# A change to a kernel

A Trainium2 kernel in Tile. Each change is traced through the code before it is run; then its result is given, and at the end why.

## The inputs

From the reference program:

~~~python
D_MODEL = 2048
BATCH = 1
SEQ = 512
DEPTH = 1
CHUNK = 64
LEFT_CHUNKS = 8
BAND = LEFT_CHUNKS + 1
N_HEADS = 16
HEAD_DIM = 64
ATTN_WIDTH = N_HEADS * HEAD_DIM
MAX_REL = 128
POOL_WINDOWS = (2, 4, 8, 16)
N_POOL_GROUPS = len(POOL_WINDOWS)
POOL_WIDTH = D_MODEL // 2
POOL_GROUP = POOL_WIDTH // N_POOL_GROUPS
IN_WIDTH = 3 * ATTN_WIDTH + POOL_WIDTH + 2 * D_MODEL
D_FF = ((8 * D_MODEL + 3 * 256 - 1) // (3 * 256)) * 256
EPS = 1e-6
NEG_INF = -1e30
kernel_name = "hybrid_chunk_attn_pool_gated_block"
_drawn_inputs = setup_inputs
def setup_inputs(seed: int = 0) -> dict:
    key = jax.random.key(seed)
    ks = jax.random.split(key, 16)
    f32 = jnp.float32
    def nrm(k, shape, fan_in):
        return jax.random.normal(k, shape, f32) * (fan_in ** -0.5)
    def gain(k, shape):
        return 1.0 + 0.02 * jax.random.normal(k, shape, f32)
    return {
        "x": jax.random.normal(ks[0], (BATCH, SEQ, D_MODEL), f32),
        "norm_mix": gain(ks[1], (DEPTH, D_MODEL)),
        "w_in": nrm(ks[2], (DEPTH, D_MODEL, IN_WIDTH), D_MODEL),
        "rel_bias": 0.1 * jax.random.normal(ks[3], (DEPTH, N_HEADS, 2 * MAX_REL + 1), f32),
        "pool_w": nrm(ks[4], (DEPTH, N_POOL_GROUPS, POOL_GROUP, POOL_GROUP), POOL_GROUP),
        "pool_scale": gain(ks[5], (DEPTH, POOL_WIDTH)),
        "w_branch_a": nrm(ks[6], (DEPTH, ATTN_WIDTH, D_MODEL), ATTN_WIDTH),
        "w_branch_b": nrm(ks[7], (DEPTH, POOL_WIDTH, D_MODEL), POOL_WIDTH),
        "w_out": nrm(ks[8], (DEPTH, D_MODEL, D_MODEL), D_MODEL),
        "norm_ffn": gain(ks[9], (DEPTH, D_MODEL)),
        "w_gate_up": nrm(ks[10], (DEPTH, D_MODEL, 2 * D_FF), D_MODEL),
        "w_down": nrm(ks[11], (DEPTH, D_FF, D_MODEL), D_FF),
        "norm_final": gain(ks[12], (D_MODEL,)),
    }
def setup_inputs(seed=0):
    import zlib
    import numpy as np
    out = dict(_drawn_inputs(seed))
    spreads = {}
    factors = {'norm_mix': 5.199,
     'rel_bias': 8.0,
     'pool_scale': 5.705,
     'norm_ffn': 14.193,
     'norm_final': 8.448}
    for name, (base, spread) in spreads.items():
        noise = np.random.default_rng([zlib.crc32(name.encode()), seed]).standard_normal(out[name].shape)
        drawn = base * np.exp(spread * noise) if base else spread * noise
        out[name] = __import__('jax').numpy.asarray(drawn.astype(out[name].dtype))
    for name, factor in factors.items():
        out[name] = (out[name] * factor).astype(out[name].dtype)
    return out
~~~

## The kernel

This version passes the check below. Parts that the changes do not touch are left out, as marked.

~~~python
import math
from collections import deque
from contextlib import ExitStack
import concourse.bass as bass
import concourse.tile as tile
from concourse import mybir
from concourse._compat import with_exitstack
from concourse.masks import make_identity
F32 = mybir.dt.float32
F32R = mybir.dt.float32r
AF = mybir.ActivationFunctionType
ALU = mybir.AluOpType
AX = mybir.AxisListType
P = 128
EPS = 1e-6
NEG_INF = -1e30
MAX_REL = 128
WINDOWS = (2, 4, 8, 16)
N_SLOTS = 31
N_SLOTS_B = 16
KU = 4
CU = 256
AHEAD = 3
SPLIT = 3
FIRST_CUTS = (2, 2, 4, 4, 4)
WARM = 7
PRODUCTS = ("P1", "P5", "P6", "P3", "P7", "P2", "P4")
NP = len(PRODUCTS)
NPAIR = 4
N_RAW2 = 6
N_C = 6
LOAD_AHEAD = 7
PAD_CONST, PAD_CONST1, PAD_SLOTS, PAD_RIGHT = 88, 64, 80, 120
T_BY_DMA = False
@with_exitstack
def hybrid_block_kernel(
    ctx: ExitStack,
    tc: tile.TileContext,
    x: bass.AP,
    norm_mix: bass.AP,
    w_in: bass.AP,
    rel_bias: bass.AP,
# ... lines 43 to 52 left out
):
    nc = tc.nc
    _, S, D = x.shape
    NT = S // P
    KD = D // P
    H = rel_bias.shape[1]
    AW = w_branch_a.shape[1]
    DH = AW // H
    KA = AW // P
    PWID = w_branch_b.shape[1]
    KB = PWID // P
    F = w_down.shape[1]
    KF = F // P
    assert S == 512 and DH == 64
    x = x[0]
    w_in, w_out, w_gate_up, w_down = w_in[0], w_out[0], w_gate_up[0], w_down[0]
    w_branch_a, w_branch_b, pool_w = w_branch_a[0], w_branch_b[0], pool_w[0]
    out = out[0]
    const = ctx.enter_context(tc.tile_pool(name="const", bufs=1))
    const.tile([P, PAD_CONST], F32, name="pad")
    stage = ctx.enter_context(tc.tile_pool(name="stage", bufs=1))
    early = ctx.enter_context(ExitStack())
    const1 = early.enter_context(tc.tile_pool(name="const1", bufs=1))
    const1.tile([P, PAD_CONST1], F32, name="pad1")
    slots = early.enter_context(tc.tile_pool(name="slots", bufs=N_SLOTS))
    xtiles = ctx.enter_context(ExitStack())
    padr = ctx.enter_context(tc.tile_pool(name="padr", bufs=1, side="right"))
    padr.tile([P, PAD_RIGHT], F32, name="pad2")
    xhl = xtiles.enter_context(tc.tile_pool(name="xhl", bufs=2 * KD, side="right"))
    early_ps = ctx.enter_context(ExitStack())
    psum = early_ps.enter_context(tc.tile_pool(name="psum", bufs=1, space=bass.MemoryType.PSUM))
    ctx.enter_context(tc.manual_schedule())
    serial = [0]
    def slot(dt=F32, name="t", pool=None):
        serial[0] += 1
        if pool is not None:
            return pool.tile([P, 512], dt, tag="b", name=f"{name}_{serial[0]}")
        return slots.tile([P, 512], dt, tag="t", name=f"{name}_{serial[0]}")
    def bank(kind):
        serial[0] += 1
        return psum.tile([P, 512], F32, tag=kind, name=f"ps{kind}_{serial[0]}", bufs=3 if kind == "d" else 5)
    mm = nc.tensor.matmul
    units = []
    def rows(w, r0, nk, c0, ncol):
        return w[r0:r0 + nk * P, c0:c0 + ncol].rearrange("(k p) c -> p k c", p=P)
    def add_panel(w, nk, c0, r0=0, cuts=None):
        k = 0
        for n in cuts or [KU] * (nk // KU):
            units.append((rows(w, r0 + k * P, n, c0, CU), n))
            k += n
        assert k == nk
    state = {"load": 0, "hi": 0, "lo": 0, "use": 0}
    raw_t, hi_t, lo_t, behind = {}, {}, {}, []
    def staged(kind, i, dt=F32R):
        return stage.tile([P, KU * CU], dt, tag=kind, name=f"{kind}{i}", bufs=AHEAD if kind == "raw" else SPLIT)
    def ku(t, nk):
        return t[:, :nk * CU].rearrange("p (k c) -> p k c", c=CU)
    def load_to(n):
        while state["load"] < min(n, len(units)):
            i = state["load"]
            ap, nk = units[i]
            raw_t[i] = staged("raw", i, F32)
            nc.sync.dma_start(ku(raw_t[i], nk), ap)
            state["load"] += 1
    def hi_to(n):
        while state["hi"] < min(n, len(units)):
            i = state["hi"]
            m = units[i][1] * CU
            load_to(i + 1)
            hi_t[i] = staged("hi", i)
            nc.scalar.activation(hi_t[i][:, :m], raw_t[i][:, :m], AF.Copy)
            state["hi"] += 1
    def lo_to(n):
        while state["lo"] < min(n, len(units)):
            i = state["lo"]
            m = units[i][1] * CU
            hi_to(i + 1)
            lo_t[i] = staged("lo", i)
            nc.vector.tensor_tensor(lo_t[i][:, :m], raw_t[i][:, :m], hi_t[i].bitcast(F32)[:, :m], op=ALU.subtract)
            del raw_t[i]
            state["lo"] += 1
    def next_unit():
        i = state["use"]
        state["use"] += 1
        ready = i + (SPLIT if i >= len(FIRST_CUTS) else 2)
        hi_to(ready)
        if i < len(FIRST_CUTS):
            lo_to(ready)
        else:
            behind.append(ready)
        load_to(ready + AHEAD - 1)
        nk = units[i][1]
        return ku(hi_t.pop(i), nk), ku(lo_t.pop(i), nk), nk
    active, waiting, later = [], deque(), []
    since = [99]
    spacing = [6]
    def step():
        now, later[:] = list(later), []
        for fn in now:
            fn()
        since[0] += 1
        if waiting and since[0] >= spacing[0]:
            active.append(waiting.popleft())
            since[0] = 0
        for g in list(active):
            if next(g, "end") == "end":
                active.remove(g)
        for n in behind:
            lo_to(n)
            load_to(n + AHEAD)
        behind.clear()
    def drain():
        while active or waiting or later:
            step()
    def product(ps, wh, wl, ah, al, start, stop):
        mm(ps, wl, ah, start=start, stop=False)
        mm(ps, wh, ah, start=False, stop=False)
        mm(ps, wh, al, start=False, stop=stop)
    def panel(nk, ah, al, evac, before=None, kind="d"):
        banks = [bank(kind), bank(kind)]
        k0, half = 0, 0
        while k0 < nk:
# ... lines 175 to 186 left out
            k0 += n
    def split(src, name, scale=None, pool=None):
        h = slot(F32R, name + "h", pool)
        l = slot(F32R, name + "l", pool)
        if scale is None:
            nc.scalar.activation(h, src, AF.Copy)
            later.append(lambda: nc.vector.tensor_tensor(l, src, h.bitcast(F32), op=ALU.subtract))
        else:
            nc.scalar.activation(h, src, AF.Copy, scale=scale)
            later.append(lambda: nc.vector.scalar_tensor_tensor(
                l, src, scale, h.bitcast(F32), op0=ALU.mult, op1=ALU.subtract))
        return h, l
    def newton(y, a, t):
        nc.vector.tensor_tensor(t, y, y, op=ALU.mult)
        nc.vector.tensor_tensor(t, t, a, op=ALU.mult)
        nc.vector.tensor_scalar(y, y, -0.5, None, op0=ALU.mult)
        nc.vector.scalar_tensor_tensor(y, t, -3.0, y, op0=ALU.add, op1=ALU.mult)
    NB = AW // CU
# ... lines 205 to 210 left out
    GA, GB = 3 * AW + PWID, 3 * AW + PWID + D
    x_cols = [(0, 128), (128, 128), (256, 256), (512, 512), (1024, 512), (1536, 512)]
    xpool = ctx.enter_context(ExitStack())
    xn_pool = xpool.enter_context(tc.tile_pool(name="xn", bufs=1, reuse_waits="tile"))
    xn = [xn_pool.tile([P, NT, n], F32, name=f"xn{c}") for c, (f0, n) in enumerate(x_cols)]
    grow = const1.tile([KD, P], F32, name="grow")
    grow2 = const1.tile([KD + KB, P], F32, name="grow2")
# ... lines 218 to 222 left out
    ident = const.tile([P, P], F32, name="ident")
    make_identity(nc, ident)
    warm = slot(mybir.dt.bfloat16, "warm")
    slots.tile([P, PAD_SLOTS], F32, tag="pad3", name="pad3", bufs=1)
# ... lines 227 to 230 left out
    BW = 640
# ... lines 232 to 236 left out
    for _ in range(WARM):
        mm(w_ps, warm[:, :P], warm, start=True, stop=True)
    gains = const.tile([P, 2 * KD + KB], F32, name="gains")
# ... lines 240 to 242 left out
    xt_dram = [tc.dram_tile([P, 512], F32, name=f"xt{k}_dram") for k in range(KD)]
    XH, XL = [None] * KD, [None] * KD
    def turn_x(k):
# ... lines 246 to 250 left out
        XH[k], XL[k] = (xhl.tile([P, 512], F32R, tag="x", name=f"x{n}{k}") for n in "hl")
# ... lines 252 to 255 left out
        nc.vector.tensor_tensor(XL[k], xt, XH[k].bitcast(F32), op=ALU.subtract)
        nc.gpsimd.dma_start(xt_dram[k], xt)
    ssq = const.tile([P, NT, len(x_cols)], F32, name="ssq")
    junk = const1.tile([P, 512], F32, name="junk")
    rstd = const.tile([P, NT], F32, name="rstd")
    r_bc = const1.tile([P, 512], F32, name="r_bc")
    small = const.tile([P, 2, NT], F32, name="small")
    def squares(c):
        for t in range(NT):
            nc.vector.tensor_tensor_reduce(out=junk[:, :x_cols[c][1]], in0=xn[c][:, t], in1=xn[c][:, t], scale=1.0,
                                           scalar=0.0, op0=ALU.mult, op1=ALU.add, accum_out=ssq[:, t, c:c + 1])
            if t % 2:
                yield
    def row_rstd(ss, y, a, tmp):
        nc.vector.tensor_reduce(a, ss, axis=AX.X, op=ALU.add)
        nc.vector.tensor_scalar(a, a, 1.0 / D, EPS, op0=ALU.mult, op1=ALU.add)
        nc.scalar.activation(y, a, AF.Sqrt)
        nc.vector.reciprocal(y, y)
        newton(y, a, tmp)
    def first_norm(then):
        yield
        yield
        for c in range(len(x_cols)):
            yield from squares(c)
        row_rstd(ssq, rstd, small[:, 0], small[:, 1])
        yield
# ... lines 282 to 285 left out
        ps = bank("a")
        nc.tensor.transpose(ps[:, :KD + KB], grow2, ident[:KD + KB, :KD + KB])
        nc.vector.tensor_copy(gains[:, KD:], ps[:, :KD + KB])
        yield
        yield from then()
    rb_dram = tc.dram_tile([H, BW], F32, name="rb_dram")
    last = 2 * MAX_REL
    nc.gpsimd.tensor_copy(rb_sb[:, last + 1:], rb_sb[:, last:last + 1].to_broadcast([H, 512 - last - 1]))
    nc.gpsimd.dma_start(rb_dram[:, :512], rb_sb)
    nc.gpsimd.dma_start(rb_dram[:, 512:], rb_sb[:, 512 - (BW - 512):])
    Q, K, KL, VS, YA = {}, {}, {}, {}, {}
    y_dram = {(b, j): tc.dram_tile([P, 512], F32, name=f"y{b}{j}_dram") for b in "ab" for j in range(KB)}
    LOHALF, HIHALF = slice(0, DH), slice(DH, 2 * DH)
    def evac_q(pair, ps):
        tmp = slot(F32, "qf")
        nc.vector.scalar_tensor_tensor(tmp, ps, 1.0 / math.sqrt(DH), r_bc, op0=ALU.mult, op1=ALU.mult)
        qa, qb = slot(F32R, "qa"), slot(F32R, "qb")
        nc.scalar.activation(qa[LOHALF], tmp[LOHALF], AF.Copy)
        nc.scalar.activation(qb[HIHALF], tmp[HIHALF], AF.Copy)
        def rest():
            nc.vector.tensor_tensor(qa[HIHALF], tmp[LOHALF], qa.bitcast(F32)[LOHALF], op=ALU.subtract)
            nc.vector.tensor_tensor(qb[LOHALF], tmp[HIHALF], qb.bitcast(F32)[HIHALF], op=ALU.subtract)
        later.append(rest)
        Q[2 * pair], Q[2 * pair + 1] = qa, qb
    def evac_k(pair, ps):
        tmp = slot(F32, "kf")
        nc.vector.tensor_tensor(tmp, ps, r_bc, op=ALU.mult)
        ka, kb, kl = slot(F32R, "ka"), slot(F32R, "kb"), slot(F32R, "kl")
        nc.scalar.activation(ka[LOHALF], tmp[LOHALF], AF.Copy)
        nc.scalar.activation(kb[HIHALF], tmp[HIHALF], AF.Copy)
        nc.scalar.activation(ka[HIHALF], tmp[LOHALF], AF.Copy)
        nc.scalar.activation(kb[LOHALF], tmp[HIHALF], AF.Copy)
        def rest():
            nc.vector.tensor_tensor(kl[LOHALF], tmp[LOHALF], ka.bitcast(F32)[LOHALF], op=ALU.subtract)
            nc.vector.tensor_tensor(kl[HIHALF], tmp[HIHALF], kb.bitcast(F32)[HIHALF], op=ALU.subtract)
        later.append(rest)
        K[2 * pair], K[2 * pair + 1] = ka, kb
        KL[pair] = kl
    def panel_v(i, pool):
        banks = [bank("d"), bank("d")]
        k0 = 0
        while k0 < KD:
            hi, lo, n = next_unit()
            for b in range(2):
                for k in range(n):
                    kk = k0 + k
                    for t in (2 * b, 2 * b + 1):
                        o = banks[b][:, (t % 2) * CU:(t % 2 + 1) * CU]
                        tok = slice(t * P, (t + 1) * P)
                        first = kk == 0 and t % 2 == 0
                        final = kk == KD - 1
                        mm(o, XH[kk][:, tok], hi[:, k], start=first, stop=False, skip_group_check=True)
                        mm(o, XH[kk][:, tok], lo[:, k], start=False, stop=False, skip_group_check=True)
                        mm(o, XL[kk][:, tok], hi[:, k], start=False, stop=final, skip_group_check=True)
                step()
                if k0 + n == KD:
                    for t in (2 * b, 2 * b + 1):
                        evac_v(i, t, banks[b][:, (t % 2) * CU:(t % 2 + 1) * CU], pool)
            k0 += n
    def evac_v(i, t, ps, pool):
        vs = slot(F32R, "vs", pool)
        v4 = vs.rearrange("p (h s d) -> p h s d", s=2, d=DH)
        p3 = ps.rearrange("p (h d) -> p h d", d=DH)
        r = rstd[:, t:t + 1]
        nc.scalar.activation(v4[:, :, 0], p3, AF.Copy, scale=r)
        later.append(lambda: nc.vector.scalar_tensor_tensor(
            v4[:, :, 1], p3, r, v4.bitcast(F32)[:, :, 0], op0=ALU.mult, op1=ALU.subtract))
        VS[i, t] = vs
    S_AT = {3: (0, 0), 2: (1, 0), 0: (1, 384), 1: (2, 0)}
    T_AT = {0: (0, 0), 1: (1, 0), 3: (1, 384), 2: (2, 0)}
    T_LEN = (512, 512, 256)
    def attention(h):
        i, pair, odd = h // (CU // DH), h // 2, h % 2
        hh = h % (CU // DH)
        hi_half = HIHALF if odd else LOHALF
        q, k, kl = Q.pop(h), K.pop(h), KL[pair]
        bias = slot(F32, "bias")
        nc.sync.dma_start(bias, bass.AP(tensor=rb_dram.tensor, offset=rb_dram.offset + h * BW + 1,
                                        ap=[[1, P], [1, 512]]))
        nc.gpsimd.memset(bias[0:64, 0:64], NEG_INF)
        stat = slots.tile([P, 4, NT], F32, tag="stat", name=f"stat{h}", bufs=3)
        mx, neg, den, inv = (stat[:, n] for n in range(4))
        ps = {}
        def scores(t):
            b, c = S_AT[t]
            if c == 0:
                ps[b] = bank("a")
            n = (t + 1) * P
            o = ps[b][:, c:c + n]
            tok = slice(t * P, (t + 1) * P)
            mm(o, q[:, tok], k[:, :n], start=True, stop=False)
            mm(o, q[hi_half, tok], kl[hi_half, :n], start=False, stop=True)
        sc = {}
        def biased(t):
            b, c = S_AT[t]
            if c == 0:
                sc[b] = slot(F32, "sc")
            n = (t + 1) * P
            nc.vector.tensor_tensor_reduce(out=sc[b][:, c:c + n], in0=ps[b][:, c:c + n],
                                           in1=bias[:, 0:n][:, ::-1], scale=1.0, scalar=-3.0e38,
                                           op0=ALU.add, op1=ALU.max, accum_out=mx[:, t:t + 1])
# ... lines 387 to 411 left out
        def turn(kt):
            b, c = T_AT[kt]
            if c == 0:
                tp[b] = bank("a")
            for t in range(kt, NT):
                sb, sc0 = S_AT[t]
                o = c + (t - kt) * P
                nc.tensor.transpose(tp[b][:, o:o + P], sc[sb][:, sc0 + kt * P:sc0 + (kt + 1) * P], ident)
        def parts_h(b):
            n = T_LEN[b]
            ph[b] = slot(F32R, "ph")
            nc.scalar.activation(ph[b][:, :n], tp[b][:, :n], AF.Copy)
        def parts_l(b):
            n = T_LEN[b]
            pl[b] = slot(F32R, "pl")
            nc.vector.tensor_tensor(pl[b][:, :n], tp[b][:, :n], ph[b].bitcast(F32)[:, :n], op=ALU.subtract)
        turn(0)
        yield
# ... lines 430 to 461 left out
    X_TURNS = {0: (2,), 1: (3,), 2: (4, 5), 3: (6, 7), 4: (8, 9), 5: (10, 11), 6: (12, 13), 7: (14, 15)}
    def turn_ahead(half):
        for k in X_TURNS.get(half, ()):
            turn_x(k)
    q0 = []
    def q0_evac():
        for m in range(2):
            evac_q(m, q0[m])
            yield
# ... lines 471 to 477 left out
    for i in range(NB):
        if i == 0:
# ... lines 480 to 484 left out
            mid = midpool.enter_context(tc.tile_pool(name="mid", bufs=N_SLOTS_B, reuse_waits="tile"))
        else:
            panel(KD, XH, XL, lambda oc, ps, i=i: evac_q(2 * i + oc, ps))
            panel(KD, XH, XL, lambda oc, ps, i=i: evac_k(2 * i + oc, ps))
        panel_v(i, mid)
        for h in range(CU // DH):
            waiting.append(attention(i * (CU // DH) + h))
    U = {}
    def evac_u(m, ps):
        U[m] = slot(F32, "u", mid)
        nc.vector.tensor_tensor(U[m], ps, r_bc, op=ALU.mult)
    inv_cnt = const1.tile([P, len(WINDOWS), 16], F32, name="inv_cnt")
# ... lines 497 to 499 left out
    def pooling(g):
        w = WINDOWS[g]
        pw = slot(F32, "pw")
        nc.sync.dma_start(pw.rearrange("p (k e) -> p k e", k=2), pool_w[g].rearrange("(k p) e -> p k e", p=P))
        pwh, pwl = split(pw, "pw")
        yield
        dh, dl = [], []
        for j in range(2):
            u = U.pop(2 * g + j)
            prev, sh = u, 1
            while sh < w:
                s = slot(F32, "s")
                nc.vector.tensor_tensor(s[:, sh:], prev[:, sh:], prev[:, :512 - sh], op=ALU.add)
                nc.vector.tensor_copy(s[:, :sh], prev[:, :sh])
                prev, sh = s, sh * 2
                yield
            d = slot(F32, "d")
            nc.vector.scalar_tensor_tensor(d[:, w:], prev[:, w:], 1.0 / w, u[:, w:], op0=ALU.mult, op1=ALU.subtract)
            nc.vector.tensor_tensor(d[:, :w], prev[:, :w], inv_cnt[:, g, :w], op=ALU.mult)
            nc.vector.tensor_tensor(d[:, :w], d[:, :w], u[:, :w], op=ALU.subtract)
            a, b = split(d, "d")
            dh.append(a)
# ... lines 522 to 524 left out
        for e in range(2):
# ... lines 526 to 530 left out
            yield
            yb = slot(F32, "yb")
            nc.scalar.activation(yb, ps, AF.Copy, scale=gains[:, 2 * KD + m:2 * KD + m + 1])
            nc.gpsimd.dma_start(y_dram["b", m], yb)
            yield
    late = ctx.enter_context(ExitStack())
    pools = {}
    righted = ctx.enter_context(ExitStack())
    def forms_pool(which, side):
        pools[which] = (righted if side == "right" else late).enter_context(
            tc.tile_pool(name=f"forms{which}", bufs=1, side=side, reuse_waits="tile"))
    def new_forms(which):
        serial[0] += 1
        return {p: pools[which].tile([P, NPAIR, 2, 256], F32R, tag=f"f{p}", name=f"f{p}_{serial[0]}") for p in PRODUCTS}
    live = [0]
    def new_half():
        while live[0] >= 2:
            yield
        live[0] += 1
        serial[0] += 1
        return pools["half"].tile([P, 2, 2, 512], F32, tag="h", name=f"half_{serial[0]}", bufs=2)
    building = [False]
    def build(forms, h, half):
        while building[0]:
            yield
        building[0] = True
        yield from build_forms(forms, h, half)
        live[0] -= 1
        building[0] = False
    def build_forms(forms, h, half):
        prs = slice(2 * h, 2 * h + 2)
        a11, a12 = half[:, :, 0, 0:256], half[:, :, 1, 0:256]
        a21, a22 = half[:, :, 0, 256:512], half[:, :, 1, 256:512]
        serial[0] += 1
        s = pools["half"].tile([P, 2, 256], F32, tag="s", name=f"s_{serial[0]}", bufs=1)
        s3 = pools["half"].tile([P, 2, 256], F32, tag="s3", name=f"s3_{serial[0]}", bufs=1)
        tt = nc.vector.tensor_tensor
        plan = [("P1", a11, 1), ("P5", s, 1), ("P7", s3, 1), ("P6", s, -1), ("P2", a12, 1), ("P3", s, 1), ("P4", a22, 1)]
        def low(p, src, sign):
            hi, lo = forms[p][:, prs, 0].bitcast(F32), forms[p][:, prs, 1]
            if sign > 0:
                tt(lo, src, hi, op=ALU.subtract)
            else:
                nc.vector.scalar_tensor_tensor(lo, src, -1.0, hi, op0=ALU.mult, op1=ALU.subtract)
        tt(s, a22, a21, op=ALU.subtract)
        tt(s3, a11, a21, op=ALU.subtract)
        for n, (p, src, sign) in enumerate(plan):
            nc.scalar.activation(forms[p][:, prs, 0], src, AF.Copy, scale=float(sign))
            if n:
                low(*plan[n - 1])
            if n == 2:
                tt(s, s, a11, op=ALU.add)
            elif n == 4:
                tt(s, s, a12, op=ALU.subtract)
            yield
        low(*plan[-1])
    def build_from(forms, tiles):
        hs = []
        for h in range(2):
            half = yield from new_half()
            for j in range(4):
                nc.sync.dma_start(half[:, j // 2, j % 2], tiles[4 * h + j])
            hs.append(half)
            yield
        for h in range(2):
            yield from build(forms, h, hs[h])
    def ctile():
        serial[0] += 1
        return cpools[-1].tile([P, 2, 512], F32, tag="c", name=f"c_{serial[0]}")
    def bank2(kind):
        serial[0] += 1
        if kind == "a":
            return ps2.tile([P, 512], F32, tag="a", name=f"psa_{serial[0]}", bufs=2)
        return ps2.tile([P, 2, 512], F32, tag=kind, name=f"ps{kind}_{serial[0]}", bufs=2 if kind == "x" else 1)
    jobs, wunits = [], []
    class Job:
        def __init__(self, w, k0, npair, c1, c2, forms, done, acc=None, preload=None):
            self.w, self.k0, self.npair, self.c, self.forms = w, k0, npair, (c1, c2), forms
            self.done, self.acc, self.preload = done, acc, preload
            self.base = len(wunits)
            self.nh = npair // 2
            jobs.append(self)
            for p in PRODUCTS:
                for h in range(self.nh):
                    wunits.append((self, p, h))
            self.raw = {}
        def quarter(self, s, f, h):
            r0 = (self.k0 + 4 * h) * P
            v = self.w[r0:r0 + 4 * P, self.c[f]:self.c[f] + 512]
            return v.rearrange("(k s p) c -> s p k c", s=2, p=P)[s]
        def at(self, p, h):
            return self.base + PRODUCTS.index(p) * self.nh + h
    loads = []
    def plan_loads():
        for j in jobs:
            for h in range(j.nh):
                loads.append((j.at("P1", h), j, "11", h))
                loads.append((j.at("P5", h) - (4 if T_BY_DMA else 0), j, "t1" if T_BY_DMA else "12", h))
                loads.append((j.at("P6", h), j, "22", h))
                if T_BY_DMA:
                    loads.append((j.at("P7", h) - 4, j, "t3", h))
                loads.append((j.at("P2", h), j, "21", h))
        loads.sort(key=lambda x: x[0])
    def rawtile(j, q, h):
        serial[0] += 1
        name = f"r{q}_{serial[0]}"
        if q == ("t1" if T_BY_DMA else "11"):
            t = stage.tile([P, KU * CU], F32, tag="raw", name=name, bufs=AHEAD)
        else:
            t = rawp.tile([P, KU * CU], F32, tag="r", name=name)
        j.raw[q, h] = t
        return t
    def wide(t):
        return t.rearrange("p (k c) -> p k c", c=512)
    def load2_to(n):
        while loads and loads[0][0] <= n:
            _, j, q, h = loads.pop(0)
            t = rawtile(j, q, h)
            s, f = {"11": (0, 0), "12": (0, 1), "21": (1, 0), "22": (1, 1), "t1": (0, 0), "t3": (1, 1)}[q]
            nc.sync.dma_start(wide(t), j.quarter(s, f, h))
            if q[0] == "t":
                nc.gpsimd.dma_start(wide(t), j.quarter(0, 1, h), accum_op=ALU.add)
    st2 = {"t": 0, "hi": 0, "lo": 0}
    def source(i):
        j, p, h = wunits[i]
        a = ("t1" if T_BY_DMA else "11") if p in ("P5", "P6") else "11"
        q = {"P1": "11", "P5": a, "P6": a, "P3": "22", "P7": "t3" if T_BY_DMA else "12", "P2": "21", "P4": "21"}[p]
        return j.raw[q, h]
# ... lines 659 to 674 left out
    def hi2_to(n):
        while st2["hi"] < min(n, len(wunits)):
            i = st2["hi"]
            t_to(i + 1)
            hi_t[-1 - i] = staged("hi", f"w{i}")
            nc.scalar.activation(hi_t[-1 - i], source(i), AF.Copy)
            st2["hi"] += 1
    def lo2_to(n):
        while st2["lo"] < min(n, len(wunits)):
            i = st2["lo"]
            hi2_to(i + 1)
            lo_t[-1 - i] = staged("lo", f"w{i}")
            nc.vector.tensor_tensor(lo_t[-1 - i], source(i), hi_t[-1 - i].bitcast(F32), op=ALU.subtract)
            st2["lo"] += 1
    TOK = (slice(0, P), slice(P, 2 * P))
# ... lines 690 to 715 left out
    def run_job(j):
        forms, o = j.forms, {}
        X, Y = bank2("x"), None
        for n, p in enumerate(PRODUCTS):
            if p in ("P5", "P2"):
                Y = bank2("y")
            ps = Y if p in ("P5", "P3", "P2") else X
            for h in range(j.nh):
                i = j.base + n * j.nh + h
                load2_to(i + LOAD_AHEAD)
                t_to(i + SPLIT + 1)
                hi2_to(i + SPLIT)
                lo2_to(i + SPLIT)
                hi, lo = wide(hi_t.pop(-1 - i)), wide(lo_t.pop(-1 - i))
                for t in range(2):
                    for k in range(2):
                        fh, fl = forms[p][:, 2 * h + k, 0, TOK[t]], forms[p][:, 2 * h + k, 1, TOK[t]]
                        first = p in ("P1", "P5", "P2") and h == 0 and k == 0
                        last = h == j.nh - 1 and k == 1
                        mm(ps[:, t], fh, lo[:, k], start=first, stop=False, skip_group_check=True)
                        mm(ps[:, t], fh, hi[:, k], start=False, stop=False, skip_group_check=True)
                        mm(ps[:, t], fl, hi[:, k], start=False, stop=last, skip_group_check=True)
                step()
                if h == j.nh - 1:
                    later.append(lambda p=p, ps=ps: evacuate(j, p, ps, o))
                    if j is jobs[-1] and p in ("P2", "P4"):
                        step()
    def tok2(ap, th, c0):
        return ap[th * 256:(th + 1) * 256, c0:c0 + 512].rearrange("(t p) c -> p t c", p=P)
    BLK = ("11", "12", "21", "22")
    x1p = {(p, b): tc.dram_tile([P, 2, 512], F32, name=f"x1p{p}{b}") for p in range(2) for b in BLK}
    x1d = {(p, b): tc.dram_tile([P, 2, 512], F32, name=f"x1d{p}{b}") for p in range(2) for b in BLK}
    ssq1 = const.tile([P, NT, 4], F32, name="ssq1")
    sq = const.tile([P, 512], F32, name="sq")
    r2 = const.tile([P, NT], F32, name="r2")
    fin = const.tile([P, 2, NT], F32, name="fin")
    def turned(src, th, half):
        for c2 in range(2):
            ps = bank2("a")
            for c in range(2):
                for t in range(2):
                    nc.tensor.transpose(ps[:, (2 * c + t) * P:(2 * c + t + 1) * P],
                                        src[:, t, (2 * c2 + c) * P:(2 * c2 + c + 1) * P], ident)
            yield
            o = half[:, c2, :, th * 256:(th + 1) * 256]
            nc.scalar.activation(o, ps.rearrange("p (s n) -> p s n", s=2), AF.Copy)
    def x1_squares(p, b, c):
        th, fb = int(b[0]) - 1, int(b[1]) - 1
        nc.gpsimd.dma_start(x1d[p, b], c)
        yield
        for t in range(2):
            nc.scalar.activation(sq, c[:, t], AF.Square,
                                 accum_out=ssq1[:, 2 * th + t, 2 * p + fb:2 * p + fb + 1])
            yield
    def turned_all(forms, fb, cs, m0=None):
        half = yield from new_half()
        for n in range(4):
            ps = bank2("a")
            for tt in range(NT):
                nc.tensor.transpose(ps[:, tt * P:(tt + 1) * P], cs[tt // 2][:, tt % 2, n * P:(n + 1) * P], ident)
            yield
            g = 1.0 if m0 is None else gains[:, m0 + n:m0 + n + 1]
            nc.scalar.activation(half[:, n // 2, n % 2], ps, AF.Copy, scale=g)
        yield from build(forms() , fb, half)
    def gu_of(p):
        if p not in gu_forms:
            gu_forms[p] = new_forms("AB"[p])
        return gu_forms[p]
    def wait_then(n, g):
        for _ in range(n):
            yield
        yield from g
    def in_turn(*gs):
        for g in gs:
            yield from g
    def o_done(kb, p):
        ready = {}
        def done(b, c):
            if kb == 0:
                nc.gpsimd.dma_start(x1p[p, b], c)
                return
            ready[b] = c
            active.append(wait_then(3 if b == "12" else 1, x1_squares(p, b, c)))
            if b[0] == "2":
                fb = int(b[1]) - 1
                cs = ready["1" + b[1]], c
                active.append(wait_then(2, turned_all(lambda: gu_of(p), fb, cs, KD + p * 8 + fb * 4)))
        return done
    gu_forms = {}
    zp = {(p, b): tc.dram_tile([P, 2, 512], F32, name=f"zp{p}_{b}") for p in range(4) for b in BLK}
    sg = {(f, p, th): tc.dram_tile([P, 2, 512], F32, name=f"sg{f}_{p}_{th}")
          for f in range(2) for p in range(4) for th in range(2)}
    td = {(p, b): tc.dram_tile([P, 2, 512], F32, name=f"t{p}_{b}") for p in range(2) for b in BLK}
    m_forms = {}
    branch_run = [0]
    def z_done(kb, p):
        def gate(b, c):
            th, f = int(b[0]) - 1, int(b[1]) - 1
            for t in range(2):
                nc.scalar.activation(c[:, t], c[:, t], AF.Sigmoid, scale=rstd[:, 2 * th + t:2 * th + t + 1])
                yield
            nc.gpsimd.dma_start(sg[f, p, th], c)
        def done(b, c):
            if kb == 0:
                nc.gpsimd.dma_start(zp[p, b], c)
            else:
                active.append(wait_then(2 if b == "12" else 0, gate(b, c)))
        return done
    def gated(which, p, b, c):
        s = ctile()
        nc.sync.dma_start(s, sg[which, 2 * p + int(b[1]) - 1, int(b[0]) - 1])
        yield
        yield
        nc.vector.tensor_tensor(c, c, s, op=ALU.mult)
    def b_done(p):
        def store_t(b, c):
            yield from gated(0, p, b, c)
            nc.gpsimd.dma_start(td[p, b], c)
        def done(b, c):
            active.append(store_t(b, c))
        return done
    def a_done(p):
        ready = {}
        def merge(b, c):
            yield from gated(1, p, b, c)
            nc.gpsimd.dma_start(c, td[p, b], accum_op=ALU.add)
            ready[b] = c
            if b[0] == "2":
                fb = int(b[1]) - 1
                yield
                yield
                yield from turned_all(lambda: m_forms[p] if p in m_forms else m_forms.setdefault(p, new_forms("AB"[p])),
                                      fb, (ready["1" + b[1]], c))
        def done(b, c):
            active.append(merge(b, c))
        return done
    def second_norm():
        row_rstd(ssq1, r2, fin[:, 0], fin[:, 1])
        yield
    NG = F // 512
    gp = {(p, b): tc.dram_tile([P, 2, 512], F32, name=f"gp{p}_{b}") for p in range(NG) for b in BLK}
    hid = {}
    def hidden(p, th, gate, up):
        for t in range(2):
            nc.scalar.activation(gate[:, t], gate[:, t], AF.Silu, scale=r2[:, 2 * th + t:2 * th + t + 1])
        yield
        for t in range(2):
            nc.vector.scalar_tensor_tensor(up[:, t], up[:, t], r2[:, 2 * th + t:2 * th + t + 1], gate[:, t],
                                           op0=ALU.mult, op1=ALU.mult)
            yield
        yield
        if p not in hid:
            hid[p] = yield from new_half()
        yield from turned(up, th, hid[p])
        if th == 1:
            yield from build_down(p)
    def g_done(kb, p):
        got = {}
        def done(b, c):
            if kb == 0:
                nc.gpsimd.dma_start(gp[p, b], c)
                return
            got[b] = c
            if b == "11":
                active.append(hidden(p, 0, got["11"], got["12"]))
            elif b == "21":
                active.append(hidden(p, 1, got["21"], got["22"]))
        return done
    d_forms = {}
    down_run = [0]
    gates_run = [0]
    def build_down(p):
        b, h = (p + 1) // 2, (p + 1) % 2 if p else 0
        last = b == n_down - 1
        while gates_run[0] < NG if last else down_run[0] < 2 * b:
            yield
        if b not in d_forms:
            d_forms[b] = new_forms("B" if last else "A")
        yield from build(d_forms[b], h, hid.pop(p))
    n_down = (NG + 1) // 2
    ssq2 = const.tile([P, NT, 4], F32, name="ssq2")
    r3 = const.tile([P, 2, NT], F32, name="r3")
    def d_done(b, p):
        def done(blk, c):
            if b < n_down - 1:
                nc.gpsimd.dma_start(x1d[p, blk], c, accum_op=ALU.add)
            else:
                last_done(p, blk, c)
        return done
    ys = {}
    FINAL = (1, "21")
    def last_done(p, blk, c):
        th, fb = int(blk[0]) - 1, int(blk[1]) - 1
        ys[p, blk] = y = c
        f0 = p * 1024 + fb * 512
        def rest():
            for t in range(2):
                col = ssq2[:, 2 * th + t, 2 * p + fb:2 * p + fb + 1]
                nc.scalar.activation(sq, y[:, t], AF.Square, accum_out=col)
                if (p, blk) != FINAL:
                    nc.vector.tensor_tensor(y[:, t], y[:, t], gf[:, f0:f0 + 512], op=ALU.mult)
                if p == 0 or fb:
                    yield
        def end():
            store(0, "v")
            rows(1)
            store(0, "s")
            store(1, "vs")
            yield
        if (p, blk) == (1, "11"):
            active.append(in_turn(rest(), rows_then(0)))
        elif (p, blk) == FINAL:
            active.append(in_turn(rest(), end()))
        else:
            active.append(wait_then(3 if blk == "12" else 0, rest()))
    def rows_then(th):
        rows(th)
        yield
    def rows(th):
        k = slice(2 * th, 2 * th + 2)
        row_rstd(ssq2[:, k], fin[:, 0, k], r3[:, 0, k], r3[:, 1, k])
    def store(th, engines):
        for t in range(2):
            for n in range(4):
                p, fb = n // 2, n % 2
                y = ys[p, BLK[2 * th + fb]][:, t]
                o = out[(2 * th + t) * P:(2 * th + t + 1) * P, n * 512:(n + 1) * 512]
                rr = fin[:, 0, 2 * th + t:2 * th + t + 1]
                last = (p, BLK[2 * th + fb]) == FINAL
                e = "v" if last or n == 3 or (n and not th) else "s"
                if e not in engines:
                    continue
                if last:
                    nc.vector.scalar_tensor_tensor(y, y, rr, gf[:, n * 512:(n + 1) * 512], op0=ALU.mult, op1=ALU.mult)
                elif e == "v":
# ... lines 951 to 953 left out
                (nc.sync if e == "v" else nc.scalar).dma_start(o, y)
    order = [("z", kb, p) for kb in range(2) for p in range(4)]
    order += [("b", 0, 0), ("b", 0, 1), ("a", 0, 0), ("a", 0, 1)]
    order += [("o", kb, p) for kb in range(2) for p in range(2)] + [("g", 0, p) for p in range(NG)]
    for p in range(NG):
        order.append(("g", 1, p))
        if p % 2 and p < NG - 2:
            order += [("d", p // 2, 0), ("d", p // 2, 1)]
    order += [("d", b, p) for b in (n_down - 2, n_down - 1) for p in range(2)]
    for what, b, p in order:
        if what == "z":
            acc = {k: zp[p, k] for k in BLK} if b else None
            Job(w_in, 8 * b, NPAIR, GB + p * 512, GA + p * 512, None, z_done(b, p), acc)
        elif what in "ab":
            w = w_branch_a if what == "a" else w_branch_b
            Job(w, 0, NPAIR, p * 1024, p * 1024 + 512, None, (a_done if what == "a" else b_done)(p))
        elif what == "o":
            acc = {k: tok2(x, int(k[0]) - 1, p * 1024 + (int(k[1]) - 1) * 512) for k in BLK}
            if b == 1:
                acc = {k: x1p[p, k] for k in BLK}
            Job(w_out, 8 * b, NPAIR, p * 1024, p * 1024 + 512, None, o_done(b, p), acc)
        elif what == "g":
            acc = {k: gp[p, k] for k in BLK} if b else None
            Job(w_gate_up, 8 * b, NPAIR, p * 512, F + p * 512, None, g_done(b, p), acc)
# ... lines 978 to 982 left out
    for n, i in enumerate(u_order):
        if n == len(u_order) - 1:
            load2_to(1)
            lo2_to(1)
        panel(KD, XH, XL, lambda oc, ps, i=i: evac_u(2 * i + oc, ps))
        active.append(pooling(i))
    lo2_to(2)
    XH = XL = None
    xtiles.close()
    forms_pool("A", "right")
    pools["half"] = righted.enter_context(tc.tile_pool(name="half", bufs=2, side="right", reuse_waits="tile"))
    z_forms = {0: new_forms("A")}
    active.append(build_from(z_forms[0], xt_dram[:8]))
    spacing[0] = 0
    drain()
    midpool.close()
    early.close()
    early_ps.close()
    forms_pool("B", "left")
    rawp = late.enter_context(tc.tile_pool(name="raw2", bufs=N_RAW2, reuse_waits="tile"))
    cpools = [late.enter_context(tc.tile_pool(name="c", bufs=N_C, reuse_waits="tile"))]
    ps2 = late.enter_context(tc.tile_pool(name="psum2", bufs=1, space=bass.MemoryType.PSUM, reuse_waits="tile"))
    y_forms = {}
    def build_y(which):
        y_forms[which] = new_forms("B" if which == "a" else "A")
        yield from build_from(y_forms[which], [y_dram[which, j] for j in range(KA)])
    def build_z1():
        z_forms[1] = new_forms("B")
        yield from build_from(z_forms[1], xt_dram[8:])
    load2_to(LOAD_AHEAD - 2)
    lo2_to(SPLIT - 1)
    for n, (what, b, p) in enumerate(order):
        j = jobs[n]
        if what == "z":
            if p == 0:
                active.append(build_y("b") if b else build_z1())
            j.forms = z_forms[b]
        elif what in "ab":
            if (what, p) == ("b", 0):
                active.append(build_y("a"))
            j.forms = y_forms[what]
        elif what == "o":
            j.forms = m_forms[b]
        elif what == "g":
            if (b, p) == (0, 0):
                active.append(wait_then(14, second_norm()))
            if b == 0:
                j.forms = gu_forms[0]
            else:
                j.forms = gu_forms[1]
        else:
            if b == n_down - 1 and p == 0:
                while active:
                    step()
                righted.close()
                ypool = late.enter_context(tc.tile_pool(name="y", bufs=8, reuse_waits="tile", side="right"))
                gf = ypool.tile([P, D], F32, name="gf", bufs=1)
                nc.gpsimd.dma_start(gf, bass.AP(tensor=norm_final.tensor, offset=norm_final.offset, ap=[[0, P], [1, D]]))
                cpools.append(ypool)
            j.forms = d_forms[b]
        run_job(j)
        down_run[0] += what == "d"
        gates_run[0] += (what, b) == ("g", 1)
    while active or later:
        step()
_INS = ["x", "norm_mix", "w_in", "rel_bias", "pool_w", "pool_scale", "w_branch_a", "w_branch_b",
        "w_out", "norm_ffn", "w_gate_up", "w_down", "norm_final"]
_OUT = (1, 512, 2048)
def kernel(**inputs):
    import numpy as np
    import concourse.bacc as bacc
    from concourse.bass_utils import run_bass_kernel_spmd
    nc = bacc.Bacc("TRN2", target_bir_lowering=False, num_devices=1, dynamic_dma_scratch_size=2048)
    arrays, args = {}, []
    for name in _INS:
        a = np.ascontiguousarray(inputs[name])
        arrays[f"in_{name}"] = a
        args.append(nc.dram_tensor(f"in_{name}", a.shape, mybir.dt.from_np(a.dtype), kind="ExternalInput").ap())
    args.append(nc.dram_tensor("out_0", _OUT, F32, kind="ExternalOutput").ap())
    with tile.TileContext(nc) as tc:
        hybrid_block_kernel(tc, *args)
    r = run_bass_kernel_spmd(nc, [arrays], core_ids=[0])
    return r.results[0]["out_0"]
~~~

## The check

Each version is built for the chip and then run in the instruction-level simulator with its race detector on. The run must end, and the outputs must be finite and agree with the reference within bounds. A version can fail by a data race, a semaphore race, a deadlock, NaN or inf, wrong values, a read of memory that it has not written, or a refusal by the build. The simulator fills memory that was never written with NaN and refuses most reads of bytes that still belong to an earlier tile. Tile gives a tile its slot at its first write; tiles of one tag take their slots in the order in which the code first writes them, while other ready work may be reordered; a deadlock over slots is found when the kernel is built. The race detector takes semaphore waits and drains, with what follows from them, as order. Queue order serves between TensorE's matmuls and transposes, except in the row-tile case below; on another engine it does not order a compute instruction's write after an earlier compute instruction's read, whatever the distance. It also counts as data races, when nothing orders them, two engines on one PSUM bank and 32-partition quadrant, reads included; two matmuls from different row tiles of one tiling mode into one bank and quadrant; and two Pool instructions in which different Q7 cores both read or both write the same 16 partitions, the cores being counted from each operand's start partition. A wait on an engine's compute instruction covers its earlier compute instructions. Most reads of SBUF or PSUM bytes last written under another tensor's name are refused, padding included.

## Change 1, to the kernel above

~~~diff
--- before.py
+++ after.py
@@ -30,6 +30,7 @@
 N_RAW2 = 6
 N_C = 6
 LOAD_AHEAD = 7
+A_WAIT = 2
 PAD_CONST, PAD_CONST1, PAD_SLOTS, PAD_RIGHT = 88, 64, 80, 120
 T_BY_DMA = False
 @with_exitstack
@@ -310,17 +311,18 @@
     def evac_k(pair, ps):
         tmp = slot(F32, "kf")
         nc.vector.tensor_tensor(tmp, ps, r_bc, op=ALU.mult)
-        ka, kb, kl = slot(F32R, "ka"), slot(F32R, "kb"), slot(F32R, "kl")
+        ka, kb, la, lb = (slot(F32R, n) for n in ("ka", "kb", "la", "lb"))
         nc.scalar.activation(ka[LOHALF], tmp[LOHALF], AF.Copy)
         nc.scalar.activation(kb[HIHALF], tmp[HIHALF], AF.Copy)
         nc.scalar.activation(ka[HIHALF], tmp[LOHALF], AF.Copy)
         nc.scalar.activation(kb[LOHALF], tmp[HIHALF], AF.Copy)
         def rest():
-            nc.vector.tensor_tensor(kl[LOHALF], tmp[LOHALF], ka.bitcast(F32)[LOHALF], op=ALU.subtract)
-            nc.vector.tensor_tensor(kl[HIHALF], tmp[HIHALF], kb.bitcast(F32)[HIHALF], op=ALU.subtract)
+            for half in (LOHALF, HIHALF):
+                nc.vector.tensor_tensor(la[half], tmp[LOHALF], ka.bitcast(F32)[LOHALF], op=ALU.subtract)
+                nc.vector.tensor_tensor(lb[half], tmp[HIHALF], kb.bitcast(F32)[HIHALF], op=ALU.subtract)
         later.append(rest)
         K[2 * pair], K[2 * pair + 1] = ka, kb
-        KL[pair] = kl
+        KL[2 * pair], KL[2 * pair + 1] = la, lb
     def panel_v(i, pool):
         banks = [bank("d"), bank("d")]
         k0 = 0
@@ -358,7 +360,7 @@
         i, pair, odd = h // (CU // DH), h // 2, h % 2
         hh = h % (CU // DH)
         hi_half = HIHALF if odd else LOHALF
-        q, k, kl = Q.pop(h), K.pop(h), KL[pair]
+        q, k, kl = Q.pop(h), K.pop(h), KL.pop(h)
         bias = slot(F32, "bias")
         nc.sync.dma_start(bias, bass.AP(tensor=rb_dram.tensor, offset=rb_dram.offset + h * BW + 1,
                                         ap=[[1, P], [1, 512]]))
@@ -374,7 +376,7 @@
             o = ps[b][:, c:c + n]
             tok = slice(t * P, (t + 1) * P)
             mm(o, q[:, tok], k[:, :n], start=True, stop=False)
-            mm(o, q[hi_half, tok], kl[hi_half, :n], start=False, stop=True)
+            mm(o, q[:, tok], kl[:, :n], start=False, stop=True)
         sc = {}
         def biased(t):
             b, c = S_AT[t]
@@ -539,6 +541,15 @@
     def forms_pool(which, side):
         pools[which] = (righted if side == "right" else late).enter_context(
             tc.tile_pool(name=f"forms{which}", bufs=1, side=side, reuse_waits="tile"))
+    left = {"A": 0, "B": 0}
+    def get_forms(kept, key, which, n):
+        while key not in kept and left[which]:
+            yield
+        if key not in kept:
+            left[which] = n
+            kept[key] = new_forms(which)
+            kept[key].update(pool=which, built=0)
+        return kept[key]
     def new_forms(which):
         serial[0] += 1
         return {p: pools[which].tile([P, NPAIR, 2, 256], F32R, tag=f"f{p}", name=f"f{p}_{serial[0]}") for p in PRODUCTS}
@@ -556,6 +567,7 @@
         building[0] = True
         yield from build_forms(forms, h, half)
         live[0] -= 1
+        forms["built"] += 1
         building[0] = False
     def build_forms(forms, h, half):
         prs = slice(2 * h, 2 * h + 2)
@@ -776,11 +788,8 @@
             yield
             g = 1.0 if m0 is None else gains[:, m0 + n:m0 + n + 1]
             nc.scalar.activation(half[:, n // 2, n % 2], ps, AF.Copy, scale=g)
-        yield from build(forms() , fb, half)
-    def gu_of(p):
-        if p not in gu_forms:
-            gu_forms[p] = new_forms("AB"[p])
-        return gu_forms[p]
+        f = yield from forms
+        yield from build(f, fb, half)
     def wait_then(n, g):
         for _ in range(n):
             yield
@@ -799,7 +808,7 @@
             if b[0] == "2":
                 fb = int(b[1]) - 1
                 cs = ready["1" + b[1]], c
-                active.append(wait_then(2, turned_all(lambda: gu_of(p), fb, cs, KD + p * 8 + fb * 4)))
+                active.append(wait_then(2, turned_all(get_forms(gu_forms, p, "AB"[p], NG), fb, cs, KD + p * 8 + fb * 4)))
         return done
     gu_forms = {}
     zp = {(p, b): tc.dram_tile([P, 2, 512], F32, name=f"zp{p}_{b}") for p in range(4) for b in BLK}
@@ -807,7 +816,6 @@
           for f in range(2) for p in range(4) for th in range(2)}
     td = {(p, b): tc.dram_tile([P, 2, 512], F32, name=f"t{p}_{b}") for p in range(2) for b in BLK}
     m_forms = {}
-    branch_run = [0]
     def z_done(kb, p):
         def gate(b, c):
             th, f = int(b[0]) - 1, int(b[1]) - 1
@@ -842,10 +850,9 @@
             ready[b] = c
             if b[0] == "2":
                 fb = int(b[1]) - 1
-                yield
-                yield
-                yield from turned_all(lambda: m_forms[p] if p in m_forms else m_forms.setdefault(p, new_forms("AB"[p])),
-                                      fb, (ready["1" + b[1]], c))
+                for _ in range(A_WAIT):
+                    yield
+                yield from turned_all(get_forms(m_forms, p, "AB"[p], 2), fb, (ready["1" + b[1]], c))
         def done(b, c):
             active.append(merge(b, c))
         return done
@@ -882,16 +889,11 @@
                 active.append(hidden(p, 1, got["21"], got["22"]))
         return done
     d_forms = {}
-    down_run = [0]
-    gates_run = [0]
     def build_down(p):
         b, h = (p + 1) // 2, (p + 1) % 2 if p else 0
         last = b == n_down - 1
-        while gates_run[0] < NG if last else down_run[0] < 2 * b:
-            yield
-        if b not in d_forms:
-            d_forms[b] = new_forms("B" if last else "A")
-        yield from build(d_forms[b], h, hid.pop(p))
+        f = yield from get_forms(d_forms, b, "B" if last else "A", 2)
+        yield from build(f, h, hid.pop(p))
     n_down = (NG + 1) // 2
     ssq2 = const.tile([P, NT, 4], F32, name="ssq2")
     r3 = const.tile([P, 2, NT], F32, name="r3")
@@ -991,8 +993,11 @@
     xtiles.close()
     forms_pool("A", "right")
     pools["half"] = righted.enter_context(tc.tile_pool(name="half", bufs=2, side="right", reuse_waits="tile"))
-    z_forms = {0: new_forms("A")}
-    active.append(build_from(z_forms[0], xt_dram[:8]))
+    z_forms = {}
+    def build_z0():
+        f = yield from get_forms(z_forms, 0, "A", 4)
+        yield from build_from(f, xt_dram[:8])
+    active.append(build_z0())
     spacing[0] = 0
     drain()
     midpool.close()
@@ -1004,11 +1009,11 @@
     ps2 = late.enter_context(tc.tile_pool(name="psum2", bufs=1, space=bass.MemoryType.PSUM, reuse_waits="tile"))
     y_forms = {}
     def build_y(which):
-        y_forms[which] = new_forms("B" if which == "a" else "A")
-        yield from build_from(y_forms[which], [y_dram[which, j] for j in range(KA)])
+        f = yield from get_forms(y_forms, which, "B" if which == "a" else "A", 2)
+        yield from build_from(f, [y_dram[which, j] for j in range(KA)])
     def build_z1():
-        z_forms[1] = new_forms("B")
-        yield from build_from(z_forms[1], xt_dram[8:])
+        f = yield from get_forms(z_forms, 1, "B", 4)
+        yield from build_from(f, xt_dram[8:])
     load2_to(LOAD_AHEAD - 2)
     lo2_to(SPLIT - 1)
     for n, (what, b, p) in enumerate(order):
@@ -1016,20 +1021,20 @@
         if what == "z":
             if p == 0:
                 active.append(build_y("b") if b else build_z1())
-            j.forms = z_forms[b]
+            kept, key = z_forms, b
         elif what in "ab":
             if (what, p) == ("b", 0):
                 active.append(build_y("a"))
-            j.forms = y_forms[what]
+            kept, key = y_forms, what
         elif what == "o":
-            j.forms = m_forms[b]
+            kept, key = m_forms, b
         elif what == "g":
             if (b, p) == (0, 0):
                 active.append(wait_then(14, second_norm()))
             if b == 0:
-                j.forms = gu_forms[0]
+                kept, key = gu_forms, 0
             else:
-                j.forms = gu_forms[1]
+                kept, key = gu_forms, 1
         else:
             if b == n_down - 1 and p == 0:
                 while active:
@@ -1039,10 +1044,12 @@
                 gf = ypool.tile([P, D], F32, name="gf", bufs=1)
                 nc.gpsimd.dma_start(gf, bass.AP(tensor=norm_final.tensor, offset=norm_final.offset, ap=[[0, P], [1, D]]))
                 cpools.append(ypool)
-            j.forms = d_forms[b]
+            kept, key = d_forms, b
+        while key not in kept or kept[key]["built"] < j.nh:
+            step()
+        j.forms = kept[key]
         run_job(j)
-        down_run[0] += what == "d"
-        gates_run[0] += (what, b) == ("g", 1)
+        left[j.forms["pool"]] -= 1
     while active or later:
         step()
 _INS = ["x", "norm_mix", "w_in", "rel_bias", "pool_w", "pool_scale", "w_branch_a", "w_branch_b",
~~~

### Trace

1. The hunks, in order.
- `A_WAIT = 2` is a new constant.
- `evac_k`: `kl` becomes `la` and `lb`, two full `[P, 512]` F32R tiles of tag "t" in `slots`. `KL` is keyed by head.
- `attention`: `KL.pop(h)`, and the second score matmul has 128 contraction rows instead of 64.
- `left` and `get_forms`: counters for form pools A and B, and dict entries "pool" and "built".
- `build` increments `forms["built"]`.
- `turned_all` takes a generator. `gu_of`, `branch_run`, `down_run` and `gates_run` go.
- `a_done`: a loop of `A_WAIT` yields. `build_down`: `get_forms` replaces the counter wait.
- z0, z1 and y forms come through `get_forms`.
- Main loop: `while key not in kept or kept[key]["built"] < j.nh: step()`, then `left[...] -= 1` after each job.

2. Values of the scores. For an even head, `qa` has the high part of q in partitions 0-63 and the low part in 64-127. `ka` has the high part of k in both halves, so the first matmul gives (qh + ql)·kh. The new `la[half]` is `tmp[LOHALF] - ka[LOHALF]` for both halves, so the second gives (qh + ql)·kl. The old one gave qh·kl only, and the added term is the small ql·kl. For the odd head, `qb` has high in 64-127 and low in 0-63, and `lb` holds `tmp[HIHALF] - kb[HIHALF]` in both. Wrong values are not found here.

3. Operands and bytes of `la`, `lb`. Each instruction's two SBUF inputs start in one quadrant (0 and 0, or 64 and 64), so none is the cross-quadrant case that the Trainium skill's VectorE page says can hang. An output at 64 from inputs at 0 is the form `evac_q` already has, in `qa[HIHALF], tmp[LOHALF]`. All 128 partitions of both tiles are written before `kl[:, :n]` is read: the loop covers both halves. `q[:, tok]` was already read whole by the first matmul. The reads of `ka[LOHALF]` follow ScalarE writes, for which Tile sets the waits.

4. Row tiles and accumulation. Formerly the second matmul lay in a 64-row tile. Now both use all 128 rows, so no pair of row tiles arises. The start and stop flags are unchanged: in bank 1, t=2 takes columns 0-383 and t=0 takes 384-511. The first group is not reopened after the second group's start clears the bank's bits, which is the case the Trainium skill's PSUM page allows.

5. Slots: can tag "t" now exhaust 31? The pool's size in bytes does not change. A pair took Q 2, K 2, KL 1; now KL is 2. A group of four heads therefore holds 12 instead of 10 at the end of its evacuation. Heads start every 6 steps, and scores are the last readers of q, k and kl. `panel_v` takes 8 steps, and if `panel` (partly left out) also takes 8, three panels take 24, the time in which four heads start. At the next `evac_k`, about step 16, heads 0, 1 and 2 have started, so one head keeps 3. New Q takes 4, K 4, KL 4 and temporaries 2: 17, where the old form has 15.

6. Running heads add to that. A head early on holds `bias` and up to 3 `sc`; later up to 3 `sc`, 3 `ph` and 3 `pl`. Two heads at different phases take about 13: roughly 30 of 31. The softmax and the tail of `attention` are left out, so the sum cannot be closed exactly. Per-head release helps: `la` goes after the even head's scores, while the old `kl` stayed until the odd head's. V tiles are in `mid`, not here. The growth is at most about two slots; this stays open as a risk.

7. Form dictionaries. `kept[key].update(pool=which, built=0)` adds keys, and printed users index `forms[p]` by product only. Every dictionary now comes from `get_forms`, so `forms["built"] += 1` always finds its entry.

8. Counts of `left`, A first. z0: 4 jobs, 4. y "b": 2 jobs, 2. m[0]: jobs ("o",0,0) and ("o",0,1), 2. gu[0]: NG jobs; D_FF = 22·256 = 5632, so NG = 11. d[0] to d[4]: 2 each. On B: z1 4, y "a" 2, m[1] 2, gu[1] 11, d[5] 2. Each n equals the jobs that decrement it, so each pool returns to 0 before its next user.

9. Does a main-loop wait spin for ever? z0 is finished in `drain()`. `build_z1` starts in z0's first job with B at 0. y "b" starts when A is 0 after four z0 jobs, y "a" when B is 0 after z1. m[0] asks for A after the b jobs. m[1] asks for B only after `run_job` of ("a",0,1) has returned and `left` has dropped, and the wait before ("o",0,0) only steps. gu[0] and gu[1] follow the same way around ("o",1,1).

10. Halves while waiting. `turned_all` takes a half before `yield from forms`, so two waiting generators can hold both. Could an older form then starve? m[0]'s generators come from job ("a",0,0), a whole job before m[1]'s, and stand earlier in `active`. The waiters on B hold halves only until the running job ends, and that job needs no half. `building[0]` is taken only after the form exists. `ctile` tiles have been read by transposes before the wait, so the six "c" slots are not held by it.

11. Down projection. For p=0 b=0, h=0; p=1 and 2 give b=1; p=9 and 10 give b=5. d[0] has one half, and its wait is `built < j.nh`; the lines that make the d jobs are left out, but one half matches 4 k-tiles out of 44. For b=1 the old test was `down_run < 2`; the new one waits for A to fall from 2 to 0, the same moment. For b=5 the old test was `gates_run < NG`; B falls from 11 to 0 at that moment. hid[9] holds one half then and hid[10] takes the other a few steps later, while hid[7] and hid[8] were built earlier. `while active: step()` finishes them before `righted.close()`.

12. Do extra steps disturb fixed delays? `second_norm` waits 14 steps, appended before the new loop. The `x1_squares` of ("o",1,1) need at most about 3 waits and three yields after the first step, so they are traced first. `rstd` and `r2` are otherwise untouched. Since the form tiles are rewritten only after the last reader is traced, and a job is traced only after both builds, reads of unwritten forms are excluded more strictly than before.

13. Weighing. Arithmetic, operands, counters and generator waits all close. The riskiest new access is the first write of `lb`, which needs one more slot per pair; it would fail as a build deadlock if `attention` held more than estimated. What closes it as far as the print allows is `KL.pop(h)`, which ends each tile's use per head. The forecast is that the check is passed, with a slot deadlock as the runner-up.

Verdict before the run: it passes the check (chance of passing: 70 in 100).

### Result

The version passed the check. It also gave the right result on a Trainium2 chip.

## Why change 1 passed

A near version read memory that it had not written, or went out of bounds:

~~~text
RuntimeError: Attempt to read data for sbuf tensor fP1_743_7909 (id: 1160) accessed memory that's potentially conflicting with
  - fP1_605_5713 (line 546, id: 824)
~~~

From that version to this one (the hunks that bear on the fault; 5 others are left out):

~~~diff
--- before.py
+++ after.py
@@ -31,5 +31,5 @@
 N_C = 6
 LOAD_AHEAD = 7
-A_WAIT = 4
+A_WAIT = 2
 PAD_CONST, PAD_CONST1, PAD_SLOTS, PAD_RIGHT = 88, 64, 80, 120
 T_BY_DMA = False
@@ -542,4 +542,13 @@
         pools[which] = (righted if side == "right" else late).enter_context(
             tc.tile_pool(name=f"forms{which}", bufs=1, side=side, reuse_waits="tile"))
+    left = {"A": 0, "B": 0}
+    def get_forms(kept, key, which, n):
+        while key not in kept and left[which]:
+            yield
+        if key not in kept:
+            left[which] = n
+            kept[key] = new_forms(which)
+            kept[key].update(pool=which, built=0)
+        return kept[key]
     def new_forms(which):
         serial[0] += 1
@@ -559,4 +568,5 @@
         yield from build_forms(forms, h, half)
         live[0] -= 1
+        forms["built"] += 1
         building[0] = False
     def build_forms(forms, h, half):
@@ -779,9 +789,6 @@
             g = 1.0 if m0 is None else gains[:, m0 + n:m0 + n + 1]
             nc.scalar.activation(half[:, n // 2, n % 2], ps, AF.Copy, scale=g)
-        yield from build(forms() , fb, half)
-    def gu_of(p):
-        if p not in gu_forms:
-            gu_forms[p] = new_forms("AB"[p])
-        return gu_forms[p]
+        f = yield from forms
+        yield from build(f, fb, half)
     def wait_then(n, g):
         for _ in range(n):
@@ -847,6 +853,5 @@
                 for _ in range(A_WAIT):
                     yield
-                yield from turned_all(lambda: m_forms[p] if p in m_forms else m_forms.setdefault(p, new_forms("AB"[p])),
-                                      fb, (ready["1" + b[1]], c))
+                yield from turned_all(get_forms(m_forms, p, "AB"[p], 2), fb, (ready["1" + b[1]], c))
         def done(b, c):
             active.append(merge(b, c))
@@ -1019,18 +1022,18 @@
             if p == 0:
                 active.append(build_y("b") if b else build_z1())
-            j.forms = z_forms[b]
+            kept, key = z_forms, b
         elif what in "ab":
             if (what, p) == ("b", 0):
                 active.append(build_y("a"))
-            j.forms = y_forms[what]
+            kept, key = y_forms, what
         elif what == "o":
-            j.forms = m_forms[b]
+            kept, key = m_forms, b
         elif what == "g":
             if (b, p) == (0, 0):
                 active.append(wait_then(14, second_norm()))
             if b == 0:
-                j.forms = gu_forms[0]
+                kept, key = gu_forms, 0
             else:
-                j.forms = gu_forms[1]
+                kept, key = gu_forms, 1
         else:
             if b == n_down - 1 and p == 0:
@@ -1042,8 +1045,10 @@
                 nc.gpsimd.dma_start(gf, bass.AP(tensor=norm_final.tensor, offset=norm_final.offset, ap=[[0, P], [1, D]]))
                 cpools.append(ypool)
-            j.forms = d_forms[b]
+            kept, key = d_forms, b
+        while key not in kept or kept[key]["built"] < j.nh:
+            step()
+        j.forms = kept[key]
         run_job(j)
-        down_run[0] += what == "d"
-        gates_run[0] += (what, b) == ("g", 1)
+        left[j.forms["pool"]] -= 1
     while active or later:
         step()
~~~

The place most easily broken is a product job's first read of a form tile that a generator is still filling. The near version took `j.forms` from its dictionary at the start of the job, and nothing tied the first `mm` to the builds. It relied on counted steps. After `a_done`'s blocks come two yields in `gated`, `A_WAIT`, and four yields in `turned_all`: 10 with `A_WAIT = 4`, 8 with 2. The two halves are then built one after the other under `building[0]`, while one a job gives only 14 steps.

The message fits that: a read of one `fP1` tile met bytes still belonging to an earlier `fP1` tile made in `new_forms`. It does not name the job. Likely it is ("o",0,0) reading the second half of `m_forms[0]`, whose P1 was not yet written.

This version counts finished builds with `forms["built"] += 1` and holds the job in `while key not in kept or kept[key]["built"] < j.nh: step()`. In addition, `get_forms` keeps a new form from being made while `left[which]` is nonzero. The old kernel has no such wait either: it has two fixed yields in that place, the number that `A_WAIT = 2` gives, and with that delay it passed. The new wait with 4 was not run. The rule, that most reads of bytes that still belong to an earlier tile are refused, comes from the stated check, and the message shows one such refusal.

The trace in hindsight. The forecast was right. Step 12 decided it: "a job is traced only after both builds" is what the near version lacked; for d[0] one half suffices, as step 11 says. The counts of steps 8 and 11 recount: 5632 / 512 = 11, and 4, 2, 2, 11 and 2 jobs match each n. Steps 5, 6 and 13 rested on an estimate, since parts of `attention` and `panel` are left out, and step 11 on the left-out `Job` call for d. The result settles the slot doubt: 31 slots suffice for `la` and `lb`. Step 13 ranked that doubt above the form reads, the place the near version's run shows to be tight.

To carry over. When traced generators fill a tile that a later traced loop reads, check that the writes are traced before the read, for example by a wait on a count of finished builds; a fixed number of yields holds only while the delays are short enough, and a longer delay can let the read be traced before the write.
